# A change to a kernel

A Trainium2 kernel in raw Bass. Each change is traced through the code before it is run; then its result is given, and at the end why.

## The inputs

From the reference program:

~~~python
D_MODEL = 1024
BATCH = 1
SEQ = 256
DEPTH = 2
GROUP_WIDTH = D_MODEL // 4
HEAD_DIM = 64
N_FOX_HEADS = GROUP_WIDTH // HEAD_DIM
N_DIL_HEADS = GROUP_WIDTH // HEAD_DIM
N_DIFF_HEADS = GROUP_WIDTH // HEAD_DIM
DIFF_HALF = HEAD_DIM // 2
S5_CH = 16
S5_GROUPS = GROUP_WIDTH // S5_CH
S5_STATE = 64
BLOCK = 128
DIL_PAIRS = ((128, 1), (512, 4), (2048, 16))
REL_BUCKETS = 32
REL_MAX_EXACT = REL_BUCKETS // 2
REL_MAX_DIST = 2048
N_KEYS = 128
N_EXPERTS = N_KEYS * N_KEYS
PEER_HEADS = 8
PEER_TOPK = 16
PEER_QDIM = 256
PEER_CHUNK = 128
RMS_EPS = 1e-6
SPLIT_SIZES = [GROUP_WIDTH, GROUP_WIDTH, GROUP_WIDTH, N_FOX_HEADS,
               GROUP_WIDTH, GROUP_WIDTH, GROUP_WIDTH,
               GROUP_WIDTH, GROUP_WIDTH, GROUP_WIDTH,
               GROUP_WIDTH]
SPLIT_POINTS = [int(v) for v in np.cumsum(SPLIT_SIZES)[:-1]]
IN_WIDTH = int(sum(SPLIT_SIZES))
kernel_name = "hybrid_fox_dilated_diff_s5_peer"
~~~

The reference program's inputs, by name, type and shape:

~~~text
x: float32 [1, 256, 1024]
w_in: float32 [2, 1024, 2564]
b_forget: float32 [2, 4]
w_out: float32 [2, 1024, 1024]
norm_mix: float32 [2, 1024]
norm_ffn: float32 [2, 1024]
fox_q_norm: float32 [2, 64]
fox_k_norm: float32 [2, 64]
dil_q_norm: float32 [2, 64]
dil_k_norm: float32 [2, 64]
diff_q_norm: float32 [2, 32]
diff_k_norm: float32 [2, 32]
diff_lambda: float32 [2, 4, 32]
diff_out_norm: float32 [2, 64]
rel_bias: float32 [32, 8]
s5_a_re: float32 [2, 16, 64]
s5_a_im: float32 [2, 16, 64]
s5_log_dt: float32 [2, 16]
s5_b_re: float32 [2, 16, 64, 16]
s5_b_im: float32 [2, 16, 64, 16]
s5_c_re: float32 [2, 16, 16, 64]
s5_c_im: float32 [2, 16, 16, 64]
s5_d: float32 [2, 16, 16]
s5_glu_w: float32 [2, 256, 256]
s5_glu_b: float32 [2, 256]
peer_wq: float32 [2, 1024, 2048]
peer_keys: float32 [2, 8, 2, 128, 128]
peer_u: float32 [2, 16384, 1024]
peer_v: float32 [2, 16384, 1024]
~~~

## The kernel

This version passes the check below. Parts that the changes do not touch are left out, as marked.

~~~python
import math
from contextlib import ExitStack
import numpy as np
import concourse.bass as bass
from concourse import mybir
ALU = mybir.AluOpType
ACT = mybir.ActivationFunctionType
AX = mybir.AxisListType.X
F32 = mybir.dt.float32
U32 = mybir.dt.uint32
P = 128
D = 1024
SEQ = 256
NB = SEQ // P
DEPTH = 2
KC = D // P
GW = D // 4
HD = 64
NH = GW // HD
DH = HD // 2
S5_G, S5_C, S5_N = 16, 16, 64
NJ = S5_G * S5_N // P
BUCKETS, MAX_EXACT, MAX_DIST = 32, 16, 2048
NK = 128
NE = NK * NK
PH, TOPK = 8, 16
HP = 2 * PH
SLOTS = PH * TOPK
EPS = 1e-6
NEG = -1.0e30
RING_G = 4
RING = 2 * RING_G
PASSES = DEPTH * NB
HALVES = SLOTS // RING_G
IN_SPLIT = [GW, GW, GW, NH, GW, GW, GW, GW, GW, GW, GW]
IN_ORDER = [0, 4, 7, 10, 3, 1, 5, 8, 2, 6, 9]
IN_W = sum(IN_SPLIT)
SU, FF = 3 * GW, 4 * GW
ZQ_W = FF + NH
KV_W = IN_W - ZQ_W
KEYS, VALS = 0, 3 * GW
BANK_CUTS = [0, 512, 1024, 1412, 1796, 2180, IN_W]
WIN_SLOTS = 6
R_FQ, R_FK, R_DQ, R_DK = 0, 64, 128, 192
R_CQ, R_CK = 256, 288
R_CO = 320
R_BF = 384
R_LAM = 388
R_LC = 516
R_SD = 520
R_GB = 776
R_W = 1032
C_ID, C_TRI, C_ONE, C_MASK = 0, 128, 256, 384
C_TAU = 512
C_HM2, C_HM4 = 640, 642
C_IOTA = 646
C_W = 662
S_AR, S_AI, S_DT = 0, 8, 16
S_BR, S_BI = 24, 24 + NJ * S5_C
S_CR = S_BI + NJ * S5_C
S_CI = S_CR + GW
S_W = S_CI + GW
TWO_PI = 2.0 * math.pi
PI_A = 6.28125
PI_B = 0.0019340515136718750
PI_C = TWO_PI - PI_A - PI_B
ROUND = 12582912.0
def bc(ap, axis, n):
    dims = [list(d) for d in ap.ap]
    dims.insert(axis, [0, n])
    return bass.AP(ap.tensor, ap.offset, dims)
def rep(ap, n):
    return bass.AP(ap.tensor, ap.offset, [list(ap.ap[0]), [0, n]])
class Order:
    def __init__(self, eng, sem):
        self.eng, self.sem, self.n = eng, sem, 0
    def __call__(self, ins):
        ins.then_inc(self.sem, 1)
        self.n += 1
        self.eng.wait_ge(self.sem, self.n)
    def free(self, ins):
        ins.then_inc(self.sem, 1)
        self.n += 1
    def join(self):
        self.eng.wait_ge(self.sem, self.n)
def plan_steps():
    project = [[f"project {k}", f"project {k + 1}"] for k in range(0, KC, 2)]
    s5 = [["s5 in", "qk sums", "bu"], ["qk scale"], ["keys 0", "s5 turn back"]]
    attention = [["logits 0", "s5 scan"], ["keys 1"], ["weights 0", "logits 1"], ["s5 turn on 0", "heads 0", "keys 2"],
                 ["weights 1", "logits 2"], ["s5 turn on 1", "heads 1"], ["weights 2", "logits 3"], ["heads 2", "s5 out"],
                 ["weights 3"], ["heads 3", "s5 gate", "mixed"]]
    search = [["out 0"], ["out 1"], ["norm 1", "rows 1"], ["query 0"], ["score 0", "query 1"], ["score 1", "query 2"],
              ["pairs 0"], ["ids 0"], ["score 2", "query 3"], ["score 3"], ["pairs 1"], ["ids 1"]]
    mix = [["norm 0", "rows 0"]] + project + s5 + attention + search
    assert len(mix) <= HALVES
    plan = []
    def do(groups, n):
        for group in groups:
            for name in group:
                word = name.rsplit(" ", 1)
                if word[-1].isdigit():
                    plan.append((word[0], n, int(word[1])))
                else:
                    plan.append((name, n, 0))
    k = 1 + len(project)
    out = mix.index(["out 0"]) + 1
    do(mix[:1] + [["phases 0", "tables 0", "phases 1"]] + mix[1:k] + [["turned 0"]] + mix[k:k + 1] + [["lines"]]
       + mix[k + 1:out] + [["tables 1"]] + mix[out:out + 2] + [["turned 1"]] + mix[out + 2:], 0)
    for n in range(PASSES):
        left = list(mix) if n + 1 < PASSES else []
        for i in range(HALVES):
            plan.append(("dots", n, i))
            if i == 0 and n:
                plan.append(("gathered", n - 1, 0))
            plan.append(("weigh", n, i))
            late = not (left and left[0][0].startswith("norm"))
            if not late:
                plan.append(("rows of v", n, i))
            do(left[:1], n + 1)
            left = left[1:]
            if late:
                plan.append(("rows of v", n, i))
    plan.append(("gathered", PASSES - 1, 0))
    return plan
def trunk(nc, x_in, w_in, w_out, row_in, gain_mix, gain_ffn, s5_in, glu_w, peer_wq, keys_t, table_u, table_v,
          rel_bias, const_in, bucket_in, out):
    ctx = ExitStack()
    with ctx:
        def sb(name, shape, dt=F32):
            return ctx.enter_context(nc.sbuf_tensor(name, shape, dt))
        def sem(name):
            return ctx.enter_context(nc.semaphore(name))
        ring_u = sb("ring_u", [P, RING, D])
        ring_v = sb("ring_v", [P, RING, D])
        W = sb("W", [P, 16384])
        x = sb("x", [P, NB, D])
        h = sb("h", [P, NB, D])
        hT = sb("hT", [P, KC, P])
        zq = sb("zq", [P, ZQ_W])
        zkv = sb("zkv", [P, NB, KV_W])
        bias = sb("bias", [P, 2 * NH, SEQ])
        cst = sb("cst", [P, C_W])
        row = sb("row", [P, R_W])
        s5t = sb("s5t", [P, 3072])
        glu = sb("glu", [P, 2, GW])
        small = sb("small", [P, 768])
        mags = sb("mags", [P, DEPTH, NJ])
        zero = sb("zero", [P, P])
        ids = sb("ids", [P, NB, SLOTS], U32)
        gates = sb("gates", [P, NB, SLOTS])
        dots = sb("dots", [P, RING])
        acts = sb("acts", [P, RING])
        weights = sb("weights", [P, RING])
        diag = sb("diag", [P, RING, P])
        junk = sb("junk", [P, D], mybir.dt.bfloat16)
        win = W[:, 0:WIN_SLOTS * IN_W].rearrange("p (k n) -> p k n", n=IN_W)
        wout_v = W[:, 8192:16384].rearrange("p (k n) -> p k n", k=KC)
        wq_v = [W[:, 8192 + 4096 * i:12288 + 4096 * i].rearrange("p (k n) -> p k n", k=KC) for i in range(2)]
        T = W[:, 0:8192]
        ident, tri = cst[:, C_ID:C_ID + P], cst[:, C_TRI:C_TRI + P]
        triones = cst[:, C_TRI:C_TRI + 2 * P]
        ones, causal = cst[:, C_ONE:C_ONE + P], cst[:, C_MASK:C_MASK + P]
        hm2, hm4 = cst[:, C_HM2:C_HM2 + 2], cst[:, C_HM4:C_HM4 + 4]
        mixed = h
        def by(ap, n):
            return ap.rearrange("p (n k) -> p n k", k=n)
        cosT, sinT = by(s5t[:, 0:1024], P), by(s5t[:, 1024:2048], P)
        bT = by(s5t[:, 2048:2560], P)
# ... lines 169 to 173 left out
        kT = T[:, 3072:3584].rearrange("p (i k) -> p i k", k=SEQ)
        ybuf, sbuf, gT = T[:, 3584:3840], T[:, 3840:4096], T[:, 1024:1280]
        s5a, s5b, s5c, s5d = [by(T[:, 4096 + 1024 * i:5120 + 1024 * i], P) for i in range(4)]
        sq = T[:, 4096:5632]
        gain_m = [zkv[:, b, 0:D] for b in range(NB)]
        gain_f = T[:, 4096:5120]
        kts, qts = by(T[:, 0:2048], NK), by(T[:, 2048:4096], P)
        hit = T[:, 6272:7296].rearrange("p (n k a) -> p n k a", k=TOPK, a=TOPK)
        sc2, cand = by(T[:, 4096:4608], NK), by(T[:, 6272:7296], 2 * P)
        v16, i16f, best = by(T[:, 4736:4992], TOPK), by(T[:, 4992:5248], TOPK), by(T[:, 5248:5376], TOPK)
        posf, idf = T[:, 5376:5504], [T[:, 5504:5632], T[:, 5632:5760]]
        i16, pos = by(T[:, 5760:6016].bitcast(U32), TOPK), by(T[:, 6016:6144].bitcast(U32), TOPK)
        posd = T[:, 6144:6272].bitcast(U32)
        ps = ctx.enter_context(nc.psum_tensor("ps", [P, 8, 512], F32))
        toep = nc.dram_tensor("toep", [2 * NH, P, 512], F32, kind="Internal").ap()
        s5_dram = nc.dram_tensor("s5_dram", [DEPTH - 1, P, 3072], F32, kind="Internal").ap()
        once_in, bias_in, toep_out = sem("once_in"), sem("bias_in"), sem("toep_out")
        s5_in_done = [sem(f"s5_in_{n}") for n in range(DEPTH)]
        toep_ready, toep_ps, toep_copied, zero_set = sem("toep_ready"), sem("toep_ps"), sem("toep_copied"), sem("zero_set")
        s5_tabled, s5_out, out_stored = sem("s5_tabled"), sem("s5_out"), sem("out_stored")
        u_in = [sem(f"u_in{i}") for i in range(RING)]
        v_in = [sem(f"v_in{i}") for i in range(RING)]
        dots_done, gelu_done, weights_done, diag_ready, v_used = (
            sem("dots_done"), sem("gelu_done"), sem("weights_done"), sem("diag_ready"), sem("v_used"))
        acc_ps, x_done = sem("acc_ps"), sem("x_done")
        dve_step, act_step = sem("dve_step"), sem("act_step")
        win_in = [sem(f"win_in{k}") for k in range(WIN_SLOTS)]
        wq_in = [sem(f"wq_in{k}") for k in range(2)]
        row_load, gain_load, s5_load, glu_load, ffn_load, wout_load, keys_load = (
            sem("row_load"), sem("gain_load"), sem("s5_load"), sem("glu_load"), sem("ffn_load"), sem("wout_load"),
            sem("keys_load"))
        sumsq, mean_inv, rstd, h_ready = sem("sumsq"), sem("mean_inv"), sem("rstd"), sem("h_ready")
        rows_ps, rows_dve, rows_act = sem("rows_ps"), sem("rows_dve"), sem("rows_act")
        chunk_used, z_ps, z_dve, z_act = sem("chunk_used"), sem("z_ps"), sem("z_dve"), sem("z_act")
        s5_exp, s5_ang, s5_sin, s5_bx, s5_bt_ps = sem("s5_exp"), sem("s5_ang"), sem("s5_sin"), sem("s5_bx"), sem("s5_bt_ps")
        lam_sum, lam_exp = sem("lam_sum"), sem("lam_exp")
        qk_inv, qk_rstd, qk_ready = sem("qk_inv"), sem("qk_rstd"), sem("qk_ready")
        f_bias, f_ln, f_ready = sem("f_bias"), sem("f_ln"), sem("f_ready")
        keys_ps, keys_ready = sem("keys_ps"), sem("keys_ready")
        logit_ps, logit_max, p_exp, p_ready = sem("logit_ps"), sem("logit_max"), sem("p_exp"), sem("p_ready")
        pT_ps, pT_ready, o_ps, o_used = sem("pT_ps"), sem("pT_ready"), sem("o_ps"), sem("o_used")
        co_inv, co_rstd = sem("co_inv"), sem("co_rstd")
        uT_ps, um_ready, bu_ps, bu_used = sem("uT_ps"), sem("um_ready"), sem("bu_ps"), sem("bu_used")
# ... lines 217 to 222 left out
        def keys_bank(g):
            return 6 if g else 2
        plan = plan_steps()
        def walk(steps):
            for name, n, i in plan:
                if name in steps:
                    steps[name](n, i)
# ... lines 230 to 232 left out
        line_sb = ring_u[:, 4:8, :].rearrange("p a (n k) -> p (a n) k", k=512)
        s5p = [ring_v[:, 0, 0:S_W], ring_v[:, 7, 0:S_W]]
        ang, turns = by(ring_v[:, 1, :], P), by(ring_v[:, 2, :], P)
        bsc = [ring_v[:, 3, :], ring_u[:, 1, :]]
        tables_at = [s5t[:, :], ring_v[:, 4:7, :].rearrange("p a n -> p (a n)")]
        block = ctx.enter_context(nc.Block())
        @block.sync
        def _(sp):
            sp.dma_start(cst[:, :], const_in).then_inc(once_in, 16)
            sp.dma_start(x[:, :, :], x_in.rearrange("(b p) d -> p b d", p=P)).then_inc(once_in, 16)
            sp.dma_start(line, bucket_in).then_inc(once_in, 16)
            sp.dma_start(tab, rel_bias).then_inc(once_in, 16)
            for i in range(DEPTH):
                sp.dma_start(s5p[i], s5_in[i]).then_inc(s5_in_done[i], 16)
            def load_chunk(n, k):
                sp.dma_start(win[:, k % WIN_SLOTS, :], w_in[n // NB, k * P:(k + 1) * P, :]).then_inc(win_in[k % WIN_SLOTS], 16)
            for n in range(PASSES):
                layer, b = n // NB, n % NB
                if n:
                    sp.wait_ge(o_ps, 4 * n)
                sp.dma_start(gain_m[b], gain_mix[layer].partition_broadcast(P)).then_inc(gain_load, 16)
                if n:
                    sp.wait_ge(ids_ready, 2 * n)
                if b == 0:
                    sp.dma_start(row[:, :], row_in[layer].partition_broadcast(P)).then_inc(row_load, 16)
                for k in range(WIN_SLOTS):
                    load_chunk(n, k)
                if b == 0:
                    if layer:
                        sp.wait_ge(s5_out, 16 * layer)
                        sp.dma_start(s5t[:, :], s5_dram[layer - 1]).then_inc(s5_load, 16)
                    sp.dma_start(glu[:, :, :], glu_w[layer].rearrange("(k p) n -> p k n", p=P)).then_inc(glu_load, 16)
                for k in range(WIN_SLOTS, KC):
                    sp.wait_ge(chunk_used, KC * n + k - WIN_SLOTS + 1)
                    load_chunk(n, k)
                sp.wait_ge(z_ps, 6 * n + 6)
                sp.dma_start(wout_v, w_out[layer].rearrange("(k p) n -> p k n", p=P)).then_inc(wout_load, 16)
                if n == 0:
                    sp.wait_ge(toep_copied, 2 * NH)
                    sp.dma_start(toep.rearrange("n p k -> p n k"), line_sb).then_inc(toep_out, 16)
                    sp.wait_ge(toep_out, 16)
                    for i in range(2 * NH):
                        skew = bass.AP(toep.tensor, i * P * 512 + P - 1, [[511, P], [1, SEQ]])
                        sp.dma_start(bias[:, i, :], skew).then_inc(bias_in, 16)
                sp.wait_ge(y_ps, n + 1)
                sp.dma_start(gain_f, gain_ffn[layer].partition_broadcast(P)).then_inc(ffn_load, 16)
                sp.wait_ge(mixed_ready, n + 1)
                sp.dma_start(kts, keys_t[layer]).then_inc(keys_load, 16)
                sp.wait_ge(wo_ps, 2 * n + 2)
                for i in range(4):
                    if n == 0 and i == 2:
                        sp.wait_ge(s5_tabled, 2)
                        sp.dma_start(s5_dram[0], tables_at[1]).then_inc(s5_out, 16)
                    if i >= 2:
                        sp.wait_ge(qT_ps, 4 * n + i - 1)
                    sp.dma_start(wq_v[i % 2], peer_wq[layer, :, i * 512:(i + 1) * 512].rearrange("(k p) n -> p k n", p=P))\
                        .then_inc(wq_in[i % 2], 16)
            for b in range(NB):
                sp.wait_ge(x_done, PASSES - NB + b + 1)
                sp.dma_start(out[b * P:(b + 1) * P, :], x[:, b, :]).then_inc(out_stored, 16)
            sp.wait_ge(out_stored, 16 * NB)
        @block.scalar
        def _(a):
            step = Order(a, act_step)
            def phases(_, n):
                a.wait_ge(s5_in_done[n], 16)
                a.activation(small[:, 16:24], s5p[n][:, S_DT:S_DT + NJ], ACT.Exp).then_inc(s5_exp, 1)
                a.wait_ge(s5_ang, 2 * n + 1)
                a.activation(mags[:, n, :], small[:, 24:32], ACT.Exp).then_inc(s5_exp, 1)
            def lines_out(n, i):
                for j in range(2 * NH):
                    a.wait_ge(toep_ps, j + 1)
                    a.activation(line_sb[:, j, :], ps[:, j % 2, :], ACT.Copy).then_inc(toep_copied, 1)
            def tables(_, n):
                sinT, cosT = by(tables_at[n][:, 1024:2048], P), by(tables_at[n][:, 0:1024], P)
                a.wait_ge(s5_ang, 2 * n + 2)
                a.activation(sinT, ang, ACT.Sin).then_inc(s5_sin, 1)
                a.activation(cosT, ang, ACT.Sin, scale=0.5).then_inc(s5_sin, 1)
            def norm(n, i):
                m, b = 2 * n + i, n % NB
                if i == 0:
                    if n >= NB:
                        a.wait_ge(x_done, n - NB + 1)
                    elif n == 0:
                        a.wait_ge(once_in, 64)
                else:
                    a.wait_ge(x_ready, n + 1)
                a.wait_ge(rows_ps, m) if m else None
                a.activation(h[:, b, :], x[:, b, :], ACT.Square, accum_out=small[:, 0:1]).then_inc(sumsq, 1)
                a.wait_ge(mean_inv, m + 1)
                a.activation(small[:, 8:9], small[:, 4:5], ACT.Sqrt).then_inc(rstd, 1)
            def rows(n, i):
                m = 2 * n + i
                a.wait_ge(rows_ps, m + 1)
                a.activation(hT[:, 4:8, :], by(ps[:, 3 + 2 * i, :], P), ACT.Copy).then_inc(rows_act, 1)
                if i == 0 and n % NB == 0:
                    a.wait_ge(lam_sum, n // NB + 1)
                    a.activation(small[:, 42:44], small[:, 40:42], ACT.Exp).then_inc(lam_exp, 1)
            def project(n, k):
                if k < KC - 1:
                    return
                b = n % NB
                for bank, dst in ((1, zq[:, 512:1024]), (3, zkv[:, b, 384:768]), (5, zkv[:, b, 1152:1536])):
                    a.wait_ge(z_ps, 6 * n + bank + 1)
                    c0, c1 = BANK_CUTS[bank:bank + 2]
                    a.activation(dst, ps[:, 2 + bank, 0:c1 - c0], ACT.Copy).then_inc(z_act, 1)
            def qk_sums(n, i):
                a.wait_ge(f_bias, n + 1)
                step(a.activation(small[:, 56:60], small[:, 48:52], ACT.Abs))
                step(a.activation(small[:, 56:60], small[:, 56:60], ACT.Exp, scale=-1.0))
                a.activation(small[:, 64:68], small[:, 56:60], ACT.Ln, bias=1.0).then_inc(f_ln, 1)
                a.wait_ge(qk_inv, n + 1)
                a.activation(small[:, 128:160], small[:, 96:128], ACT.Sqrt).then_inc(qk_rstd, 1)
            def logits(n, g):
                nk = P * (n % NB + 1)
                lg = ps[:, 2:4, :].rearrange("p c n -> p (c n)")
                a.wait_ge(logit_max, 4 * n + g + 1)
                for i in range(4):
                    a.activation(pbuf[:, i, 0:nk], lg[:, i * nk:(i + 1) * nk], ACT.Exp, bias=small[:, 72 + i:73 + i],
                                 accum_out=small[:, 80 + i:81 + i]).then_inc(p_exp, 1)
            def head_weights(n, g):
                tiles = (4 if g < 2 else 2) * (n % NB + 1)
                a.wait_ge(pT_ps, 4 * n + g + 1)
                for c in range(0, tiles, 4):
                    m = min(4, tiles - c)
                    ins = a.activation(pT[:, c:c + m, :], by(ps[:, 4 + c // 4, 0:m * P], P), ACT.Copy)
                    if c + m == tiles:
                        ins.then_inc(pT_ready, 1)
                    else:
                        step(ins)
            def heads(n, g):
                if g == 3:
                    a.wait_ge(co_inv, n + 1)
                    a.activation(small[:, 196:200], small[:, 192:196], ACT.Sqrt).then_inc(co_rstd, 1)
            def s5_output(n, i):
                a.wait_ge(y_ready, n + 1)
                a.activation(ybuf, ybuf, ACT.Gelu_apprx_tanh).then_inc(g_ready, 1)
            def mix_end(n, i):
                a.wait_ge(glu_sum, n + 1)
                a.activation(sbuf, sbuf, ACT.Sigmoid).then_inc(glu_sig, 1)
            def out_rows(n, i):
                if i == 0:
                    a.wait_ge(mT_ps, n + 1)
                    a.activation(hT[:, 4:8, :], by(ps[:, 5, :], P), ACT.Copy).then_inc(mT_act, 1)
            def query(n, i):
                a.wait_ge(qT_ps, 4 * n + i + 1)
                a.activation(qts[:, 4 * i:4 * i + 4, :], by(ps[:, 6 + i % 2, :], P), ACT.Copy).then_inc(qT_ready, 1)
            def find_ids(n, q):
                half = gates[:, n % NB, q * SLOTS // 2:(q + 1) * SLOTS // 2]
                a.wait_ge(best_sub, 2 * n + q + 1)
                a.activation(half, half, ACT.Exp).then_inc(gate_exp, 1)
            def take_dots(n, i):
                m, g = HALVES * n + i, i % 2
                a.wait_ge(dots_done, RING_G * (m + 1))
                if m >= 2:
                    a.wait_ge(weights_done, m - 1)
                a.activation(acts[:, g * RING_G:(g + 1) * RING_G], dots[:, g * RING_G:(g + 1) * RING_G],
                             ACT.Gelu_apprx_tanh).then_inc(gelu_done, 1)
            def weigh(n, i):
                m, g = HALVES * n + i, i % 2
                a.wait_ge(weights_done, m + 1)
                if m >= 2:
                    a.wait_ge(v_used, RING_G * (m - 1))
                for s in range(g * RING_G, (g + 1) * RING_G):
                    a.activation(diag[:, s, :], ident, ACT.Copy, scale=weights[:, s:s + 1]).then_inc(diag_ready, 1)
            walk({"phases": phases, "lines": lines_out, "tables": tables, "norm": norm, "rows": rows, "project": project,
                  "qk sums": qk_sums, "logits": logits,
                  "weights": head_weights, "heads": heads, "s5 out": s5_output, "mixed": mix_end, "out": out_rows,
                  "query": query, "ids": find_ids, "dots": take_dots, "weigh": weigh})
        @block.vector
        def _(v):
            step = Order(v, dve_step)
            v.memset(zero[:, :], 0.0).then_inc(zero_set, 1)
            v.wait_ge(once_in, 64)
            v.tensor_copy(tabx, bc(tab, 2, P)).then_inc(toep_ready, 1)
            def reduce_angle(t, k):
                step(v.tensor_scalar(k, t, 1.0 / TWO_PI, ROUND, ALU.mult, ALU.add))
                step(v.tensor_scalar(k, k, ROUND, None, ALU.subtract))
                for part in (PI_A, PI_B, PI_C):
                    step(v.scalar_tensor_tensor(out=t, in0=k, scalar=-part, in1=t, op0=ALU.mult, op1=ALU.add))
            def phases(_, n):
                ar, ai = s5p[n][:, S_AR:S_AR + NJ], s5p[n][:, S_AI:S_AI + NJ]
                th, kk = small[:, 208:216], small[:, 216:224]
                v.wait_ge(s5_in_done[n], 16)
                v.wait_ge(s5_exp, 2 * n + 1)
                v.tensor_tensor(small[:, 24:32], small[:, 16:24], ar, ALU.mult).then_inc(s5_ang, 1)
                step(v.tensor_tensor(th, small[:, 16:24], ai, ALU.mult))
                reduce_angle(th, kk)
                step(v.tensor_tensor(ang, bc(th, 2, P), bc(cst[:, C_TAU:C_TAU + P], 1, NJ), ALU.mult))
                reduce_angle(ang, turns)
                v.tensor_scalar(ang, ang, 3.1415925, -3.1415925, ALU.min, ALU.max).then_inc(s5_ang, 1)
            def tables(_, n):
# ... lines 425 to 428 left out
                step(v.tensor_tensor(cosT, cosT, cosT, ALU.mult))
                step(v.tensor_scalar(cosT, cosT, -2.0, 1.0, ALU.mult, ALU.add))
                v.wait_ge(s5_exp, 2 * n + 2)
                nr, ni, den, t0, t1, cr, ci = [small[:, 288 + 8 * i:296 + 8 * i] for i in range(7)]
# ... lines 433 to 436 left out
                step(v.tensor_tensor(t1, ai, ai, ALU.mult))
                step(v.tensor_tensor(den, t0, t1, ALU.add))
                step(v.reciprocal(den, den))
                step(v.tensor_tensor(t0, nr, ar, ALU.mult))
                step(v.tensor_tensor(t1, ni, ai, ALU.mult))
                step(v.tensor_tensor(cr, t0, t1, ALU.add))
                step(v.tensor_tensor(cr, cr, den, ALU.mult))
                step(v.tensor_tensor(t0, ni, ar, ALU.mult))
# ... lines 445 to 456 left out
                step(v.tensor_tensor(b1, br, bc(ci, 2, S5_C), ALU.mult))
                step(v.tensor_tensor(b2, b0, b1, ALU.add))
                step(v.tensor_scalar(bx[:, 1, :, 0, :], b2, hm2[:, 0:1], None, ALU.mult))
                v.tensor_scalar(bx[:, 1, :, 1, :], b2, hm2[:, 1:2], None, ALU.mult).then_inc(s5_bx, 1)
                step(v.tensor_copy(cR, s5p[n][:, S_CR:S_CR + GW]))
                step(v.tensor_scalar(cI, s5p[n][:, S_CI:S_CI + GW], -1.0, None, ALU.mult))
            def turned(_, n):
                v.wait_ge(s5_bt_ps, n + 1)
                v.tensor_copy(tables_at[n][:, 2048:2560], ps[:, 1 - n, :]).then_inc(s5_tabled, 1)
            def norm(n, i):
                m, b = 2 * n + i, n % NB
                v.wait_ge(sumsq, m + 1)
                step(v.tensor_scalar(small[:, 4:5], small[:, 0:1], 1.0 / D, EPS, ALU.mult, ALU.add))
                v.reciprocal(small[:, 4:5], small[:, 4:5]).then_inc(mean_inv, 1)
                v.wait_ge(rstd, m + 1)
                v.wait_ge((gain_load, ffn_load)[i], 16 * (n + 1))
                v.scalar_tensor_tensor(out=h[:, b, :], in0=x[:, b, :], scalar=small[:, 8:9], in1=(gain_m[b], gain_f)[i],
                                       op0=ALU.mult, op1=ALU.mult).then_inc(h_ready, 1)
                v.wait_ge(h_ready, m + 1)
# ... lines 476 to 506 left out
            def qk_sums(n, i):
                b = n % NB
                f = small[:, 48:52]
                v.tensor_tensor(f, zq[:, FF:FF + NH], row[:, R_BF:R_BF + NH], ALU.add).then_inc(f_bias, 1)
                step(v.tensor_tensor(sq[:, 0:768], zq[:, 0:768], zq[:, 0:768], ALU.mult))
                step(v.tensor_tensor(sq[:, 768:1536], zkv[:, b, KEYS:KEYS + 768], zkv[:, b, KEYS:KEYS + 768], ALU.mult))
# ... lines 513 to 542 left out
            def s5_inputs(n, i):
                v.wait_ge(uT_ps, n + 1)
                v.tensor_tensor(T[:, 0:1024].rearrange("p (h j t) -> p h j t", h=2, j=4), bc(by(ps[:, 2, 0:256], P), 2, 4),
                                bc(bc(hm4, 1, 2), 3, P), ALU.mult).then_inc(um_ready, 1)
# ... lines 547 to 559 left out
            def s5_turn_back(n, i):
                v.wait_ge(bu_ps, n + 1)
                re, im = (ps[:, 4 + r:7 + r:2, :].rearrange("p h (j t) -> p h j t", t=P) for r in range(2))
                hv = lambda t: t.rearrange("p (h j) t -> p h j t", h=2)
                step(v.tensor_tensor(hv(s5a), hv(cosT), re, ALU.mult))
                step(v.tensor_tensor(hv(s5c), hv(sinT), im, ALU.mult))
                step(v.tensor_tensor(hv(s5b), hv(cosT), im, ALU.mult))
                v.tensor_tensor(hv(s5d), hv(sinT), re, ALU.mult).then_inc(bu_used, 1)
                v.wait_ge(bu_used, n + 1)
                step(v.tensor_tensor(s5a, s5a, s5c, ALU.add))
                step(v.tensor_tensor(s5b, s5b, s5d, ALU.subtract))
            carry = small[:, 384:400]
            def s5_scan(n, i):
                for j in range(NJ):
                    for c, buf in enumerate((s5a, s5b)):
                        init = 0.0 if n % NB == 0 else carry[:, c * NJ + j:c * NJ + j + 1]
                        step.free(v.tensor_tensor_scan(buf[:, j, :], rep(mags[:, n // NB, j:j + 1], P), buf[:, j, :], init,
                                                       ALU.mult, ALU.add))
                step.join()
            def s5_turn_on(n, i):
# ... lines 580 to 585 left out
                step(v.tensor_tensor(s5a, sinT, s5a, ALU.mult))
                v.tensor_tensor(s5b, s5a, s5b, ALU.add).then_inc(s5_state, 1)
                if n % NB == 0:
                    v.wait_ge(s5_state, n + 1)
                    step(v.tensor_copy(carry[:, 0:NJ], s5c[:, :, P - 1]))
                    step(v.tensor_copy(carry[:, NJ:2 * NJ], s5b[:, :, P - 1]))
            def logits(n, g):
                nk = P * (n % NB + 1)
                v.wait_ge(logit_ps, 4 * n + g + 1)
                lg = by(ps[:, 2:4, :].rearrange("p c n -> p (c n)")[:, 0:4 * nk], nk)
                step(v.reduce_max(small[:, 76:80], lg, AX))
                v.tensor_scalar(small[:, 72:76], small[:, 76:80], -1.0, None, ALU.mult).then_inc(logit_max, 1)
# ... lines 598 to 636 left out
            def s5_output(n, i):
                step(v.tensor_tensor(T[:, 2048:2304], zq[:, SU:SU + GW], row[:, R_SD:R_SD + GW], ALU.mult))
                v.wait_ge(y_ps, n + 1)
                v.tensor_tensor(ybuf, T[:, 2048:2304], ps[:, 6, 0:256], ALU.add).then_inc(y_ready, 1)
                v.wait_ge(y_ready, n + 1)
            def s5_gate(n, i):
                v.wait_ge(gT_ps, n + 1)
                v.tensor_copy(gT, ps[:, 6, 0:256]).then_inc(gT_ready, 1)
            def mix_end(n, i):
                v.wait_ge(glu_ps, n + 1)
                v.tensor_tensor(sbuf, ps[:, 6, 0:256], row[:, R_GB:R_GB + GW], ALU.add).then_inc(glu_sum, 1)
                v.wait_ge(glu_sig, n + 1)
                v.tensor_tensor(mixed[:, n % NB, 3 * GW:4 * GW], ybuf, sbuf, ALU.mult).then_inc(mixed_ready, 1)
            def out_rows(n, i):
                if i == 0:
                    v.wait_ge(mT_ps, n + 1)
                    v.tensor_copy(hT[:, 0:4, :], by(ps[:, 4, :], P)).then_inc(mT_dve, 1)
                else:
                    b = n % NB
                    v.wait_ge(wo_ps, 2 * n + 2)
                    v.tensor_tensor(x[:, b, :], x[:, b, :], ps[:, 2:4, :].rearrange("p c n -> p (c n)"), ALU.add).then_inc(x_ready, 1)
            def score(n, q):
                v.wait_ge(sc_ps, 4 * n + q + 1)
# ... lines 660 to 676 left out
            def pairs(n, q):
                four = [(4 * q + i, cand[:, i, :]) for i in range(4)]
                for k, c in four:
                    step.free(v.tensor_tensor(by(c, TOPK), bc(v16[:, 2 * k, :], 2, TOPK), bc(v16[:, 2 * k + 1, :], 1, TOPK), ALU.add))
                step.join()
                for k, c in four:
# ... lines 683 to 696 left out
            def find_ids(n, q):
                b, heads, half = n % NB, slice(4 * q, 4 * q + 4), slice(q * SLOTS // 2, (q + 1) * SLOTS // 2)
                g3 = by(gates[:, b, half], TOPK)
                v.tensor_tensor(g3, best[:, heads, :], bc(best[:, heads, 0], 2, TOPK), ALU.subtract).then_inc(best_sub, 1)
# ... lines 701 to 703 left out
                for s in range(2):
                    if s == 0:
                        step(v.tensor_single_scalar(posd[:, half], pos_f, 4, op=ALU.logical_shift_right))
                    else:
                        step(v.tensor_single_scalar(posd[:, half], pos_f, TOPK - 1, op=ALU.bitwise_and))
                    step(v.tensor_copy(posf[:, half], posd[:, half]))
                    step(v.tensor_tensor(hit.rearrange("p n k a -> p (n k) a"), bc(posf[:, half], 2, TOPK),
                                         bc(cst[:, C_IOTA:C_IOTA + TOPK], 1, SLOTS // 2), ALU.is_equal))
                    step(v.tensor_tensor(hit, hit, bc(i4[:, :, s, :], 2, TOPK), ALU.mult))
                    step(v.reduce_sum(idf[s][:, half], hit.rearrange("p n k a -> p (n k) a"), AX))
                step(v.scalar_tensor_tensor(out=idf[0][:, half], in0=idf[0][:, half], scalar=float(NK), in1=idf[1][:, half],
                                            op0=ALU.mult, op1=ALU.add))
                step(v.tensor_scalar(idf[0][:, half], idf[0][:, half], row[:, R_LC + 2:R_LC + 3], None, ALU.add))
                v.tensor_copy(ids[:, b, half], idf[0][:, half]).then_inc(ids_ready, 1)
                v.wait_ge(gate_exp, 2 * n + q + 1)
                step(v.reduce_sum(small[:, 400:404], g3, AX))
                step(v.reciprocal(small[:, 400:404], small[:, 400:404]))
                v.tensor_tensor(g3, g3, bc(small[:, 400:404], 2, TOPK), ALU.mult).then_inc(gates_ready, 1)
                v.wait_ge(gates_ready, 2 * n + q + 1)
            def take_dots(n, i):
                m, g, b = HALVES * n + i, i % 2, n % NB
                for j in range(RING_G):
                    s = g * RING_G + j
                    v.wait_ge(u_in[s], 16 * (m // 2 + 1))
                    if m or j:
                        v.wait_ge(dots_done, RING_G * m + j)
                    if m >= 2 and j == 0:
                        v.wait_ge(gelu_done, m - 1)
                    v.tensor_tensor_reduce(junk[:, :], ring_u[:, s, :], h[:, b, :], 1.0, 0.0, ALU.mult, ALU.add,
                                           dots[:, s:s + 1]).then_inc(dots_done, 1)
            def weigh(n, i):
                m, g, b = HALVES * n + i, i % 2, n % NB
                ss = slice(g * RING_G, (g + 1) * RING_G)
                v.wait_ge(gelu_done, m + 1)
                if m >= 2:
                    v.wait_ge(diag_ready, RING_G * (m - 1))
                v.tensor_tensor(weights[:, ss], acts[:, ss], gates[:, b, i * RING_G:(i + 1) * RING_G], ALU.mult)\
                    .then_inc(weights_done, 1)
            def gathered(n, i):
                v.wait_ge(acc_ps, n + 1)
                v.tensor_copy(x[:, n % NB, :], ps[:, 0:2, :].rearrange("p c n -> p (c n)")).then_inc(x_done, 1)
            walk({"phases": phases, "tables": tables, "turned": turned, "norm": norm, "rows": rows, "project": project, "qk sums": qk_sums, "qk scale": qk_scale, "s5 in": s5_inputs, "keys": keys,
                  "s5 turn back": s5_turn_back, "s5 scan": s5_scan, "s5 turn on": s5_turn_on, "logits": logits,
                  "weights": head_weights, "heads": heads, "s5 out": s5_output, "s5 gate": s5_gate, "mixed": mix_end,
                  "out": out_rows, "score": score, "pairs": pairs, "ids": find_ids, "dots": take_dots,
                  "weigh": weigh, "gathered": gathered})
        @block.tensor
        def _(pe):
            def turn_rows(src, bank, done):
                for k in range(KC):
                    mm = pe.transpose(ps[:, bank + k // 4, (k % 4) * P:(k % 4 + 1) * P], src[:, k * P:(k + 1) * P], ident)
                mm.then_inc(done, 1)
            pe.wait_ge(once_in, 64)
            def rows(n, i):
                m, b = 2 * n + i, n % NB
                pe.wait_ge(h_ready, m + 1)
                if i == 0 and n:
                    pe.wait_ge(sc_used, 4 * n)
                if i == 1:
                    pe.wait_ge(mT_act, n + 1)
                turn_rows(h[:, b, :], 2 + 2 * i, rows_ps)
            def turned(_, n):
                pe.wait_ge(s5_bx, n + 1)
                if n:
                    pe.wait_ge(toep_copied, 2 * NH)
                for k in range(4):
                    mm = pe.transpose(ps[:, 1 - n, k * P:(k + 1) * P], bsc[n][:, 512 + k * P:512 + (k + 1) * P], ident)
                mm.then_inc(s5_bt_ps, 1)
            def lines_out(n, i):
                pe.wait_ge(toep_ready, 1)
                pe.wait_ge(s5_tabled, 1)
                for j in range(2 * NH):
                    if j >= 2:
                        pe.wait_ge(toep_copied, j - 1)
                    pe.matmul(ps[:, j % 2, :], tabx[:, j, :], line, start=True, stop=True).then_inc(toep_ps, 1)
            def project(n, k):
                if k == 0:
# ... lines 781 to 791 left out
                if k < KC - 1:
                    mm.then_inc(chunk_used, 1)
                else:
                    pe.sem_inc(chunk_used, 1)
            def s5_inputs(n, i):
                pe.wait_ge(z_act, 3 * n + 3)
                pe.wait_ge(z_dve, 4 * n + 4)
                for j in range(2):
                    mm = pe.transpose(ps[:, 2, j * P:(j + 1) * P], zq[:, SU + j * P:SU + (j + 1) * P], ident)
                mm.then_inc(uT_ps, 1)
            def bu(n, i):
                pe.wait_ge(um_ready, n + 1)
                if n < NB:
                    pe.wait_ge(s5_tabled, 1)
                else:
                    pe.wait_ge(s5_load, 16 * (n // NB))
                for hf in range(2):
                    for r in range(2):
                        for j in range(4):
                            mm = pe.matmul(ps[:, 4 + 2 * hf + r, j * P:(j + 1) * P], bT[:, 2 * r + hf, :], um[:, 4 * hf + j, :],
                                           start=True, stop=True)
                mm.then_inc(bu_ps, 1)
# ... lines 814 to 874 left out
            def heads(n, g):
                b = n % NB
                pe.wait_ge(pT_ready, 4 * n + g + 1)
                pe.wait_ge(keys_ready, 3 * n + min(g + 2, 3))
                if g:
                    pe.wait_ge(o_used, 4 * n + g)
                v0 = VALS + (0, GW, 2 * GW, 2 * GW + P)[g]
                for i in range(4 if g < 2 else 2):
                    for s in range(b + 1):
                        mm = pe.matmul(ps[:, 7, 256 + i * HD:256 + (i + 1) * HD], pT[:, i * (b + 1) + s, :],
                                       zkv[:, s, v0 + i * HD:v0 + (i + 1) * HD], start=(s == 0), stop=(s == b))
                mm.then_inc(o_ps, 1)
            def s5_output(n, i):
                pe.wait_ge(s5_state, n + 1)
                for j in range(NJ):
                    y = ps[:, 6, j * 32:(j + 1) * 32]
                    pe.matmul(y, s5c[:, j, :], cR[:, 32 * j:32 * (j + 1)], start=True, stop=False)
                    mm = pe.matmul(y, s5b[:, j, :], cI[:, 32 * j:32 * (j + 1)], start=False, stop=True)
                mm.then_inc(y_ps, 1)
            def s5_gate(n, i):
                pe.wait_ge(g_ready, n + 1)
                for j in range(2):
                    mm = pe.transpose(ps[:, 6, j * P:(j + 1) * P], ybuf[:, j * P:(j + 1) * P], ident)
                mm.then_inc(gT_ps, 1)
            def mix_end(n, i):
                pe.wait_ge(gT_ready, n + 1)
                pe.wait_ge(glu_load, 16 * (n // NB + 1))
                for j in range(2):
                    mm = pe.matmul(ps[:, 6, 0:256], gT[:, j * P:(j + 1) * P], glu[:, j, :], start=(j == 0), stop=(j == 1))
                mm.then_inc(glu_ps, 1)
            def out_rows(n, c):
                if c == 0:
                    pe.wait_ge(mixed_ready, n + 1)
                    turn_rows(mixed[:, n % NB, :], 4, mT_ps)
                    pe.wait_ge(mT_dve, n + 1)
                    pe.wait_ge(mT_act, n + 1)
                    pe.wait_ge(wout_load, 16 * (n + 1))
                for k in range(KC):
                    mm = pe.matmul(ps[:, 2 + c, :], hT[:, k, :], wout_v[:, k, c * 512:(c + 1) * 512], start=(k == 0), stop=(k == KC - 1))
                mm.then_inc(wo_ps, 1)
            def query(n, q):
                if q == 0:
                    pe.wait_ge(rows_dve, 2 * n + 2)
                    pe.wait_ge(rows_act, 2 * n + 2)
                elif q >= 2:
                    pe.wait_ge(qT_ready, 4 * n + q - 1)
                pe.wait_ge(wq_in[q % 2], 16 * (2 * n + q // 2 + 1))
                for i in range(4):
                    for k in range(KC):
                        mm = pe.matmul(ps[:, 6 + q % 2, i * P:(i + 1) * P], wq_v[q % 2][:, k, i * P:(i + 1) * P], hT[:, k, :],
                                       start=(k == 0), stop=(k == KC - 1))
                mm.then_inc(qT_ps, 1)
            def score(n, q):
                if q == 0:
                    pe.wait_ge(keys_load, 16 * (n + 1))
                    pe.wait_ge(x_ready, n + 1)
                pe.wait_ge(qT_ready, 4 * n + q + 1)
                for i in range(4):
                    mm = pe.matmul(ps[:, 2 + q, i * NK:(i + 1) * NK], qts[:, 4 * q + i, :], kts[:, 4 * q + i, :], start=True, stop=True)
                mm.then_inc(sc_ps, 1)
            def add_rows(n, i):
                m, g, b = HALVES * n + i, i % 2, n % NB
                if i == 0:
                    if n:
                        pe.wait_ge(x_done, n)
                    else:
                        pe.wait_ge(s5_tabled, DEPTH)
                        pe.wait_ge(zero_set, 1)
                    for c in range(2):
                        pe.matmul(ps[:, c, :], zero[:, :], x[:, b, c * 512:(c + 1) * 512], start=True, stop=False,
                                  skip_group_check=True)
                for j in range(RING_G):
                    s = g * RING_G + j
                    pe.wait_ge(v_in[s], 16 * (m // 2 + 1))
                    pe.wait_ge(diag_ready, RING_G * m + j + 1)
                    for c in range(2):
                        mm = pe.matmul(ps[:, c, :], diag[:, s, :], ring_v[:, s, c * 512:(c + 1) * 512], start=False, stop=False,
                                       skip_group_check=True)
                    mm.then_inc(v_used, 1)
                if i == HALVES - 1:
                    for c in range(2):
                        mm = pe.matmul(ps[:, c, :], ident, x[:, b, c * 512:(c + 1) * 512], start=False, stop=True,
                                       skip_group_check=True)
                    mm.then_inc(acc_ps, 1)
            walk({"lines": lines_out, "turned": turned, "rows": rows, "project": project, "s5 in": s5_inputs, "bu": bu, "keys": keys, "logits": logits,
                  "weights": head_weights, "heads": heads, "s5 out": s5_output, "s5 gate": s5_gate, "mixed": mix_end,
                  "out": out_rows, "query": query, "score": score, "rows of v": add_rows})
        @block.gpsimd
        def _(gp):
            gp.wait_ge(toep_out, 16)
            gp.wait_ge(s5_out, 16 * (DEPTH - 1))
            for n in range(PASSES):
                b = n % NB
                for i in range(HALVES):
                    if i % (HALVES // 2) == 0:
                        gp.wait_ge(ids_ready, 2 * n + i // (HALVES // 2) + 1)
                    m = HALVES * n + i
                    for k in range(RING_G * i, RING_G * (i + 1)):
                        if m >= 2:
                            gp.wait_ge(dots_done, SLOTS * n + k - RING + 1)
                        gp.indirect_dma_start(ring_u[:, k % RING, :], None, table_u,
                                              bass.IndirectOffsetOnAxis(ap=ids[:, b, k:k + 1], axis=0)).then_inc(u_in[k % RING], 16)
                    for k in range(RING_G * i, RING_G * (i + 1)):
                        if m >= 2:
                            gp.wait_ge(v_used, SLOTS * n + k - RING + 1)
                        gp.indirect_dma_start(ring_v[:, k % RING, :], None, table_v,
                                              bass.IndirectOffsetOnAxis(ap=ids[:, b, k:k + 1], axis=0)).then_inc(v_in[k % RING], 16)
def shape_constants():
    c = np.zeros((P, C_W), np.float32)
    p = np.arange(P)
    c[:, C_ID:C_ID + P] = np.eye(P)
    c[:, C_TRI:C_TRI + P] = p[:, None] <= p[None, :]
    c[:, C_ONE:C_ONE + P] = 1.0
    c[:, C_MASK:C_MASK + P] = np.where(p[None, :] <= p[:, None], 0.0, NEG)
    c[:, C_TAU:C_TAU + P] = p + 1
    for i in range(2):
        c[:, C_HM2 + i] = p // 64 == i
    for i in range(4):
        c[:, C_HM4 + i] = p // 32 == i
    c[:, C_IOTA:C_IOTA + TOPK] = np.arange(TOPK)
    return c
def bucket_constants():
    dist = 255 - np.arange(512)
# ... lines 998 to 1007 left out
    c[BUCKETS + 1] = np.where(dist >= 0, 0.0, NEG)
    return c
def mask_rows():
    c = np.zeros((2, 2 * NH), np.float32)
    c[0, :NH] = c[1, NH:] = 1.0
    return c
def layer_constants():
    c = np.zeros((DEPTH, 4), np.float32)
    for n in range(DEPTH):
        lam = 0.8 - 0.6 * math.exp(-0.3 * n)
        c[n] = lam, 1.0 - lam, n * NE, 0.0
    return c
def kernel(x, w_in, b_forget, w_out, norm_mix, norm_ffn, fox_q_norm, fox_k_norm, dil_q_norm, dil_k_norm,
           diff_q_norm, diff_k_norm, diff_lambda, diff_out_norm, rel_bias, s5_a_re, s5_a_im, s5_log_dt,
# ... lines 1022 to 1024 left out
    L = DEPTH
# ... lines 1026 to 1028 left out
    def by_state(t):
        t = np.asarray(t)
        t = t.reshape((L, NJ, 2, S5_N) + t.shape[3:])
        t = np.moveaxis(t, 1, 3)
        return t.reshape((L, P, -1))
    def c_blocks(t):
        t = np.asarray(t)
        o = np.zeros((L, 2, S5_N, NJ, 2, S5_C), t.dtype)
        for g in range(2):
            o[:, g, :, :, g, :] = t.reshape(L, NJ, 2, S5_C, S5_N)[:, :, g].transpose(0, 3, 1, 2)
        return o.reshape(L, P, GW)
    parts = np.split(np.asarray(w_in), np.cumsum(IN_SPLIT)[:-1], axis=2)
    w_in = np.concatenate([parts[i] for i in IN_ORDER], axis=2)
# ... lines 1042 to 1053 left out
    args = {k: nc.dram_tensor(k, v.shape, mybir.dt.from_np(v.dtype), kind="ExternalInput").ap() for k, v in arrays.items()}
    out = nc.dram_tensor("out", (SEQ, D), F32, kind="ExternalOutput").ap()
# ... lines 1056 to 1059 left out
~~~

## The check

Each version is built for the chip and then run in the instruction-level simulator with its race detector on. The run must end, and the outputs must be finite and agree with the reference within bounds. A version can fail by a data race, a semaphore race, a deadlock, NaN or inf, wrong values, a read of memory that it has not written, or a refusal by the build. The simulator fills memory that was never written with NaN and refuses most reads of bytes that still belong to an earlier tile.

## Change 1, to the kernel above

~~~diff
--- before.py
+++ after.py
@@ -83,6 +83,13 @@
         self.n += 1
     def join(self):
         self.eng.wait_ge(self.sem, self.n)
+def summed_on_vector(n, k):
+    i = k // RING_G
+    return n + 1 < PASSES and k % RING_G == RING_G - 1 and (1 <= i <= 5 or 8 <= i <= 19)
+def tensor_sums(t):
+    return sum(not summed_on_vector(k // SLOTS, k % SLOTS) for k in range(t))
+def vector_sums(t):
+    return t - tensor_sums(t)
 def plan_steps():
     project = [[f"project {k}", f"project {k + 1}"] for k in range(0, KC, 2)]
     s5 = [["s5 in", "qk sums", "bu"], ["qk scale"], ["keys 0", "s5 turn back"]]
@@ -145,7 +152,6 @@
         glu = sb("glu", [P, 2, GW])
         small = sb("small", [P, 768])
         mags = sb("mags", [P, DEPTH, NJ])
-        zero = sb("zero", [P, P])
         ids = sb("ids", [P, NB, SLOTS], U32)
         gates = sb("gates", [P, NB, SLOTS])
         dots = sb("dots", [P, RING])
@@ -189,13 +195,13 @@
         s5_dram = nc.dram_tensor("s5_dram", [DEPTH - 1, P, 3072], F32, kind="Internal").ap()
         once_in, bias_in, toep_out = sem("once_in"), sem("bias_in"), sem("toep_out")
         s5_in_done = [sem(f"s5_in_{n}") for n in range(DEPTH)]
-        toep_ready, toep_ps, toep_copied, zero_set = sem("toep_ready"), sem("toep_ps"), sem("toep_copied"), sem("zero_set")
+        toep_ready, toep_ps, toep_copied = sem("toep_ready"), sem("toep_ps"), sem("toep_copied")
         s5_tabled, s5_out, out_stored = sem("s5_tabled"), sem("s5_out"), sem("out_stored")
         u_in = [sem(f"u_in{i}") for i in range(RING)]
         v_in = [sem(f"v_in{i}") for i in range(RING)]
         dots_done, gelu_done, weights_done, diag_ready, v_used = (
             sem("dots_done"), sem("gelu_done"), sem("weights_done"), sem("diag_ready"), sem("v_used"))
-        acc_ps, x_done = sem("acc_ps"), sem("x_done")
+        v_summed, acc_ps, x_done = sem("v_summed"), sem("acc_ps"), sem("x_done")
         dve_step, act_step = sem("dve_step"), sem("act_step")
         win_in = [sem(f"win_in{k}") for k in range(WIN_SLOTS)]
         wq_in = [sem(f"wq_in{k}") for k in range(2)]
@@ -392,9 +398,11 @@
                 m, g = HALVES * n + i, i % 2
                 a.wait_ge(weights_done, m + 1)
                 if m >= 2:
-                    a.wait_ge(v_used, RING_G * (m - 1))
-                for s in range(g * RING_G, (g + 1) * RING_G):
-                    a.activation(diag[:, s, :], ident, ACT.Copy, scale=weights[:, s:s + 1]).then_inc(diag_ready, 1)
+                    a.wait_ge(v_used, tensor_sums(RING_G * (m - 1)))
+                for j in range(RING_G):
+                    s = g * RING_G + j
+                    if not summed_on_vector(n, RING_G * i + j):
+                        a.activation(diag[:, s, :], ident, ACT.Copy, scale=weights[:, s:s + 1]).then_inc(diag_ready, 1)
             walk({"phases": phases, "lines": lines_out, "tables": tables, "norm": norm, "rows": rows, "project": project,
                   "qk sums": qk_sums, "logits": logits,
                   "weights": head_weights, "heads": heads, "s5 out": s5_output, "mixed": mix_end, "out": out_rows,
@@ -402,7 +410,6 @@
         @block.vector
         def _(v):
             step = Order(v, dve_step)
-            v.memset(zero[:, :], 0.0).then_inc(zero_set, 1)
             v.wait_ge(once_in, 64)
             v.tensor_copy(tabx, bc(tab, 2, P)).then_inc(toep_ready, 1)
             def reduce_angle(t, k):
@@ -736,12 +743,21 @@
                 ss = slice(g * RING_G, (g + 1) * RING_G)
                 v.wait_ge(gelu_done, m + 1)
                 if m >= 2:
-                    v.wait_ge(diag_ready, RING_G * (m - 1))
+                    v.wait_ge(diag_ready, tensor_sums(RING_G * (m - 1)))
                 v.tensor_tensor(weights[:, ss], acts[:, ss], gates[:, b, i * RING_G:(i + 1) * RING_G], ALU.mult)\
                     .then_inc(weights_done, 1)
+                for j in range(RING_G):
+                    s, k = g * RING_G + j, RING_G * i + j
+                    if summed_on_vector(n, k):
+                        v.wait_ge(weights_done, m + 1)
+                        v.wait_ge(v_in[s], 16 * (m // 2 + 1))
+                        v.scalar_tensor_tensor(out=x[:, b, :], in0=ring_v[:, s, :], scalar=weights[:, s:s + 1], in1=x[:, b, :],
+                                               op0=ALU.mult, op1=ALU.add).then_inc(v_summed, 1)
+                        v.wait_ge(v_summed, vector_sums(SLOTS * n + k + 1))
             def gathered(n, i):
                 v.wait_ge(acc_ps, n + 1)
-                v.tensor_copy(x[:, n % NB, :], ps[:, 0:2, :].rearrange("p c n -> p (c n)")).then_inc(x_done, 1)
+                b = n % NB
+                v.tensor_tensor(x[:, b, :], x[:, b, :], ps[:, 0:2, :].rearrange("p c n -> p (c n)"), ALU.add).then_inc(x_done, 1)
             walk({"phases": phases, "tables": tables, "turned": turned, "norm": norm, "rows": rows, "project": project, "qk sums": qk_sums, "qk scale": qk_scale, "s5 in": s5_inputs, "keys": keys,
                   "s5 turn back": s5_turn_back, "s5 scan": s5_scan, "s5 turn on": s5_turn_on, "logits": logits,
                   "weights": head_weights, "heads": heads, "s5 out": s5_output, "s5 gate": s5_gate, "mixed": mix_end,
@@ -933,29 +949,24 @@
                     mm = pe.matmul(ps[:, 2 + q, i * NK:(i + 1) * NK], qts[:, 4 * q + i, :], kts[:, 4 * q + i, :], start=True, stop=True)
                 mm.then_inc(sc_ps, 1)
             def add_rows(n, i):
-                m, g, b = HALVES * n + i, i % 2, n % NB
+                m, g = HALVES * n + i, i % 2
                 if i == 0:
                     if n:
                         pe.wait_ge(x_done, n)
                     else:
                         pe.wait_ge(s5_tabled, DEPTH)
-                        pe.wait_ge(zero_set, 1)
+                for j in range(RING_G):
+                    s, k = g * RING_G + j, RING_G * i + j
+                    if summed_on_vector(n, k):
+                        continue
+                    pe.wait_ge(v_in[s], 16 * (m // 2 + 1))
+                    pe.wait_ge(diag_ready, tensor_sums(SLOTS * n + k + 1))
                     for c in range(2):
-                        pe.matmul(ps[:, c, :], zero[:, :], x[:, b, c * 512:(c + 1) * 512], start=True, stop=False,
-                                  skip_group_check=True)
-                for j in range(RING_G):
-                    s = g * RING_G + j
-                    pe.wait_ge(v_in[s], 16 * (m // 2 + 1))
-                    pe.wait_ge(diag_ready, RING_G * m + j + 1)
-                    for c in range(2):
-                        mm = pe.matmul(ps[:, c, :], diag[:, s, :], ring_v[:, s, c * 512:(c + 1) * 512], start=False, stop=False,
-                                       skip_group_check=True)
+                        mm = pe.matmul(ps[:, c, :], diag[:, s, :], ring_v[:, s, c * 512:(c + 1) * 512], start=(k == 0),
+                                       stop=(k == SLOTS - 1), skip_group_check=True)
                     mm.then_inc(v_used, 1)
                 if i == HALVES - 1:
-                    for c in range(2):
-                        mm = pe.matmul(ps[:, c, :], ident, x[:, b, c * 512:(c + 1) * 512], start=False, stop=True,
-                                       skip_group_check=True)
-                    mm.then_inc(acc_ps, 1)
+                    pe.sem_inc(acc_ps, 1)
             walk({"lines": lines_out, "turned": turned, "rows": rows, "project": project, "s5 in": s5_inputs, "bu": bu, "keys": keys, "logits": logits,
                   "weights": head_weights, "heads": heads, "s5 out": s5_output, "s5 gate": s5_gate, "mixed": mix_end,
                   "out": out_rows, "query": query, "score": score, "rows of v": add_rows})
@@ -976,7 +987,11 @@
                                               bass.IndirectOffsetOnAxis(ap=ids[:, b, k:k + 1], axis=0)).then_inc(u_in[k % RING], 16)
                     for k in range(RING_G * i, RING_G * (i + 1)):
                         if m >= 2:
-                            gp.wait_ge(v_used, SLOTS * n + k - RING + 1)
+                            old = SLOTS * n + k - RING
+                            if summed_on_vector(old // SLOTS, old % SLOTS):
+                                gp.wait_ge(v_summed, vector_sums(old + 1))
+                            else:
+                                gp.wait_ge(v_used, tensor_sums(old + 1))
                         gp.indirect_dma_start(ring_v[:, k % RING, :], None, table_v,
                                               bass.IndirectOffsetOnAxis(ap=ids[:, b, k:k + 1], axis=0)).then_inc(v_in[k % RING], 16)
 def shape_constants():
~~~

### Trace

1. Hunks in order.
 - New `summed_on_vector`, `tensor_sums`, `vector_sums`: slot k=4i+3 of halves 1–5 and 8–19, in passes 0–2 (PASSES=4), moves to the vector engine.
 - `zero` and `zero_set` go; semaphore `v_summed` comes.
 - Scalar `weigh`: the wait on `v_used` is recounted and `diag` is skipped for moved slots.
 - Vector: the memset is removed; `weigh` recounts `diag_ready` and adds `ring_v*weight` into `x[:, b, :]`; `gathered` adds PSUM banks 0–1 to x.
 - Tensor `add_rows`: the opening zero matmul and closing identity matmul go; start is at k=0, stop at k=127; `acc_ps` now comes from `pe.sem_inc(acc_ps, 1)`.
 - GpSimd: the reuse wait for `ring_v` splits between `v_summed` and `v_used`.

2. Counts. Per moved pass, 5+12=17 slots are vector sums and 111 tensor sums. First moved slot is k=7 (i=1): the vector waits `v_summed` >= vector_sums(8)=1. For i=5, k=23 gives 5; for i=8, k=35 gives 6; for i=19, k=79 gives 17. In pass 1, k=7 gives vector_sums(136)=18, which is right. In pass 3 nothing is moved, and tensor_sums still counts 111*3 first. The counts agree with the increments.

3. Is `diag` or `weights` overwritten too soon? At m=3 the scalar waits `v_used >= tensor_sums(8)`=7: slots 0–6, all tensor users of halves 0 and 1. Vector `weigh` at m=3 waits `diag_ready >= 7`, so the scalar's reads of half 1's weights are over; the vector's own read of weight 7 ended by its wait on `v_summed`. Closed.

4. Does the PE wait on the right diag? At n=0, k=8 it waits `diag_ready >= tensor_sums(9)`=8: slots 0–6 and 8. Diags are issued in that order by one strict FIFO engine. Closed.

5. Ring reuse. For k=15, old=7 is moved and gpsimd waits `v_summed >= 1`, which is posted by the instruction that reads slot 7. For k=31, old=23 waits for 5. For k=39, old=31 (i=7) is not moved and takes `v_used >= tensor_sums(32)`=27. The next gather into the slot therefore follows its last reader, and `v_in[s]` cannot advance before the vector's wait `16*(m//2+1)` is met. Closed.

6. Can the vector's new wait on `v_in` deadlock? At weigh(n, i), slot 4i+3 needs gpsimd past v rows 4i..4i+3, whose waits name half i-2. On the PE, rows of half i-2 come after the mixing group of i-2; the vector issued its part of that group before dots(n, i-1). The scalar's diags of i-2 come before that group as well. u rows of half i precede v rows on gpsimd and need dots of i-2 only. All printed dependencies point backwards in the plan. No cycle is found; the PE bodies of several mixing steps are left out.

7. Accesses to x. In pass n, `x[:, b, :]` was last written by `out_rows(n, 1)` and read by the scalar Square, whose `sumsq` the vector awaited. Adds into x serialize through `v_summed`. The mixing for n+1 uses the other block, and scalar norm(n+1, 0) waits `x_done >= n`, which `gathered(n-1)` supplies just before. The PE no longer reads x. The output DMA waits on `x_done`. These orders hold.

8. Operands. `scalar_tensor_tensor` has two SBUF tensors and a [P,1] scalar, all starting in partition 0. `gathered` has one PSUM input and one SBUF input, within the single PSUM input that the Trainium skill allows ("PSUM — Partial Sum Buffer"). Removing `zero` frees 512 bytes per partition; no printed use of `zero` or `zero_set` remains.

9. PSUM start. k=0 is never moved, so `start=(k == 0)` clears and overwrites each of banks 0 and 1 once; later k accumulate over full 128 partitions and 512 columns. k=127 lies in i=31, not moved, so the stop is issued. x is added afterwards by the vector, so the arithmetic is complete. For n=0 `s5_tabled >= 2` orders the earlier users; for n>0 `x_done >= n` does. Closed.

10. Who tells the vector that the last accumulation has landed? Before, `mm.then_inc(acc_ps, 1)` sat on the closing matmul. Now the last matmul, k=127 c=1, carries `mm.then_inc(v_used, 1)`, and a separate `pe.sem_inc(acc_ps, 1)` follows with no wait in between. The vector then does `v.wait_ge(acc_ps, n + 1)` and reads `ps[:, 0:2, :]`.

11. Is a separate increment a completion signal? The same page of the Trainium skill says that semaphore operations on the sequencer wait for earlier instructions to be dispatched, not completed, and that an increment on a trailing nop is unsafe; the increment belongs on the producing matmul or on a drain. In-order MATMUL completion does not help, since the increment is not a matmul.

12. Does another wait cover it? Before `gathered(n)` the vector runs weigh(n, 31) and, for n<3, dots(n+1, 0). Their waits are `gelu_done`, `diag_ready >= tensor_sums(4(m-1))`, `u_in` and `dots_done`. The `diag_ready` wait says nothing of PE completion for half 31. The u rows of (n+1, 0) follow gpsimd's v rows of half 31, which wait on `v_used` of half 29 only. No path from k=127's `v_used` reaches the vector. For n=3 `gathered` follows at once.

13. The existing `pe.sem_inc(chunk_used, 1)` is different: printed waits on `chunk_used` inside a pass reach KC*n+2, and the next pass's loads sit behind `ids_ready`. Nothing printed takes that increment as the matmul's completion, so it lends no support to `acc_ps`.

14. Weighing. Slot counts, ring reuse and the x chain hold. The unclosed place is the read of banks 0 and 1 in `gathered`, ordered only by a sequencer-side increment after the last matmuls. It is open in every pass, first at the end of pass 0: a matmul write and a vector read of one PSUM bank with nothing between. The forecast is a data race, with the reservation that the simulator's treatment of `sem_inc` as dispatch or completion is not shown.

Verdict before the run: it fails with a data race (chance of passing: 29 in 100).

### Result

The version failed with a data race.

~~~text
PsumBankConflict: PSUM bank conflict (core 0): DVE READ(ps) and the earlier PE WRITE(ps) both use PSUM bank 0, partitions 0-31, and nothing orders them: the earlier instruction is PE instruction #967 and engine DVE is only synchronized with PE instructions through #952.
Prior Instruction I-7259 :  PE Matmult wait:S[diag_ready]>=111 out=[dt.float32@ps_set:[[4096, 128], [1, 512]]] in=[dt.float32@ring_v_set+7168:[[8192, 128], [1, 512]], dt.float32@diag_set+896:[[1024, 128], [1, 128]]] start_tensor_calc=False stop_tensor_calc=True tile_size=(128, 128) tile_position=(0, 0) 
Current Instruction I-3316 : DVE TensorTensor wait:S[acc_ps]>=1 out=[dt.float32@x_set:[[2048, 128], [1, 1024]]] in=[dt.float32@x_set:[[2048, 128], [1, 1024]], dt.float32@ps_set:[[4096, 128], [1, 1024]]] op=AluOpType.add  update:S[x_done]++1
~~~

## Trying a fix

Steps 10 to 12 found it: PE #967, the bank 0 matmul of k=127 behind `diag_ready>=111`, races the DVE add in `gathered`, whose `acc_ps>=1` covers PE only through #952. The wait must take the last matmul's own increment, `v_used`.

~~~diff
--- before.py
+++ after.py
@@ -202,5 +202,5 @@
         dots_done, gelu_done, weights_done, diag_ready, v_used = (
             sem("dots_done"), sem("gelu_done"), sem("weights_done"), sem("diag_ready"), sem("v_used"))
-        v_summed, acc_ps, x_done = sem("v_summed"), sem("acc_ps"), sem("x_done")
+        v_summed, x_done = sem("v_summed"), sem("x_done")
         dve_step, act_step = sem("dve_step"), sem("act_step")
         win_in = [sem(f"win_in{k}") for k in range(WIN_SLOTS)]
@@ -756,5 +756,5 @@
                         v.wait_ge(v_summed, vector_sums(SLOTS * n + k + 1))
             def gathered(n, i):
-                v.wait_ge(acc_ps, n + 1)
+                v.wait_ge(v_used, tensor_sums(SLOTS * (n + 1)))
                 b = n % NB
                 v.tensor_tensor(x[:, b, :], x[:, b, :], ps[:, 0:2, :].rearrange("p c n -> p (c n)"), ALU.add).then_inc(x_done, 1)
@@ -966,6 +966,4 @@
                                        stop=(k == SLOTS - 1), skip_group_check=True)
                     mm.then_inc(v_used, 1)
-                if i == HALVES - 1:
-                    pe.sem_inc(acc_ps, 1)
             walk({"lines": lines_out, "turned": turned, "rows": rows, "project": project, "s5 in": s5_inputs, "bu": bu, "keys": keys, "logits": logits,
                   "weights": head_weights, "heads": heads, "s5 out": s5_output, "s5 gate": s5_gate, "mixed": mix_end,
~~~

The wait becomes 111, 222, 333 and 461, each reached by the completion of k=127, c=1; its c=0 matmul completes earlier. The next `v_used` increment lies behind the PE's wait on `x_done`, so it follows this wait. The new demand is met by matmuls placed before `gathered`, and no cycle is seen. What remains is a second fault, hidden so far, in the vector sums or the ring reuse; the counts in the trace make that unlikely. Chance of passing: 91 in 100.

The patched version passed the check.

The run confirms that the `v_used` wait orders `gathered` after the last matmuls and that the recounted sums hold; it was a simulator run, not one on a chip. The patch cures the fault. It gives up no part of the change: all 17 vector sums per pass in passes 0 to 2 stay, and the wait asks for nothing beyond the matmuls whose banks are read. No printed line shows another place to mend.

## Why change 1 failed

The deciding rule is in the PSUM page of the Trainium skill: an increment signals completion when it sits on the producing engine instruction or on a drain, and one on a trailing sequencer instruction, with no wait or drain in between, does not. Before the change it sat on the closing identity matmul for c=1, the last writer of bank 1. Matmuls complete in program order, so it also covered the c=0 matmul, the last writer of bank 0, and that protected the read in `gathered`. The "must" before the patch is therefore too strict: `acc_ps` on a drain after the last matmul would order the read too.

By the same page a chip could be harmed too, by `PSUM_COLLISION` and wrong reads (not run).

The trace in hindsight. One line of step 6 is too general: for i=2 the group of half 0 opens with `norm 0`, so `late` is false and the PE issues that half's `rows of v` before the group, not after it. That order still points backwards in the plan, so the finding of no cycle stands. Step 6 also says that the u rows of half i need the dots of i-2 only. For i=16 gpsimd first waits `ids_ready` >= 2n+2 as well, which `find_ids(n, 1)` meets; the plan puts that before pass n begins, so no cycle arises there either. Steps 10 to 12 decided it and hold. Step 12's bound, "`v_used` of half 29 only", agrees with the message: half 29 ends at k=119, and its second matmul lies 15 matmuls before the one at #967, likely #952.

The result settles step 14's reservation: the checker does not take `sem_inc` as completion. The pass of the patched version also supports step 6, which rested partly on left-out PE bodies, and the counts of steps 2 to 5, which the patch keeps. Step 13 likewise leans on `project`, partly left out. No second fault showed in the run.

To carry over. When a change takes a completion increment off the producing engine instruction and posts it as a separate semaphore instruction, check whether any other wait orders the reader after the completion of the last producer. If none does, put the increment on that producer or on a drain, or wait for an increment that the producer already carries.
